# A change to a kernel

A Trainium2 kernel in raw Bass. Each change is traced through the code before it is run; then its result is given, and at the end why.

## The inputs

From the reference program:

~~~python
D_MODEL = 1024
BATCH = 1
SEQ = 1024
DEPTH = 2
GRID_W = 64
CTX_LEN = 256
HEAD_DIM = 64
ROPE_THETA = 10000.0
NORM_EPS = 1e-6
Q_BLOCK = 128
MIX_WIDTH = D_MODEL
A_HEADS = (MIX_WIDTH // 2) // (2 * HEAD_DIM)
A_QK = A_HEADS * 2 * HEAD_DIM
A_VDIM = 2 * HEAD_DIM
A_WIDTH = A_HEADS * A_VDIM
B_HEADS = (MIX_WIDTH // 2) // HEAD_DIM
B_WIDTH = B_HEADS * HEAD_DIM
NA_ROWS = 8
NA_COLS = 16
EVEN_IN = 2 * A_QK + A_WIDTH + 3 * B_WIDTH
C_HEADS = (MIX_WIDTH // 2) // HEAD_DIM
C_KV_HEADS = 2
C_REP = C_HEADS // C_KV_HEADS
C_Q = C_HEADS * HEAD_DIM
C_KV = C_KV_HEADS * HEAD_DIM
WINDOW = 128
D_HEADDIM = 64
D_INNER = MIX_WIDTH // 2
D_HEADS = D_INNER // D_HEADDIM
D_GROUPS = 2
D_HPG = D_HEADS // D_GROUPS
D_STATE = 128
D_CONV = 5
D_XBC = D_INNER + 2 * D_GROUPS * D_STATE
SSD_CHUNK = 128
ODD_IN = C_Q + 2 * C_KV + D_XBC + D_INNER + 2 * D_HEADS
N_EXPERTS = 16
EXPERT_FF = D_MODEL
CAPACITY_FACTOR = 2
~~~

The reference program's inputs, by name, type and shape:

~~~text
x: float32 [1, 1024, 1024]
c: float32 [1, 1024]
ctx: float32 [1, 256, 1024]
c_ctx: float32 [1024]
l0_w_mod: float32 [1024, 6144]
l0_b_mod: float32 [6144]
l0_g_pre_mix: float32 [1024]
l0_g_post_mix: float32 [1024]
l0_g_pre_ffn: float32 [1024]
l0_g_post_ffn: float32 [1024]
l0_w_in: float32 [1024, 3072]
l0_w_out: float32 [1024, 1024]
l0_lam_q1: float32 [64]
l0_lam_k1: float32 [64]
l0_lam_q2: float32 [64]
l0_lam_k2: float32 [64]
l0_subln_g: float32 [128]
l0_rpb: float32 [8, 15, 31]
l0_w_router: float32 [1024, 16]
l0_w_gate: float32 [16, 1024, 1024]
l0_w_up: float32 [16, 1024, 1024]
l0_w_down: float32 [16, 1024, 1024]
l1_w_mod: float32 [1024, 6144]
l1_b_mod: float32 [6144]
l1_g_pre_mix: float32 [1024]
l1_g_post_mix: float32 [1024]
l1_g_pre_ffn: float32 [1024]
l1_g_post_ffn: float32 [1024]
l1_w_in: float32 [1024, 2320]
l1_w_out: float32 [1024, 1024]
l1_sinks: float32 [8]
l1_conv_w: float32 [5, 1, 1024]
l1_conv_b: float32 [1024]
l1_a_log_f: float32 [8]
l1_a_log_b: float32 [8]
l1_dt_bias_f: float32 [8]
l1_dt_bias_b: float32 [8]
l1_d_skip: float32 [8]
l1_gnorm_g: float32 [512]
l1_w_router: float32 [1024, 16]
l1_w_gate: float32 [16, 1024, 1024]
l1_w_up: float32 [16, 1024, 1024]
l1_w_down: float32 [16, 1024, 1024]
~~~

## The kernel

This version passes the check below. Parts that the changes do not touch are left out, as marked.

~~~python
from contextlib import ExitStack
import math
import concourse.bass as bass
from concourse import mybir
F32 = mybir.dt.float32
I32 = mybir.dt.int32
U32 = mybir.dt.uint32
ALU = mybir.AluOpType
ACT = mybir.ActivationFunctionType
AX = mybir.AxisListType
P = 128
BANK = 512
D = 1024
KD = D // P
SEQ, CTX = 1024, 256
NTX, NTC = SEQ // P, CTX // P
NT = NTX + NTC
ROWS = SEQ + CTX
EPS = 1e-6
NEG = -1e30
E = 16
CAPX, CAPC = 2 * SEQ // E, 2 * CTX // E
HD = 64
START = 1
# ... lines 25 to 27 left out
    def __init__(self, nc, stack):
        self.nc, self.stack, self.ready, self.spent, self.count = nc, stack, [], [], 0
# ... lines 30 to 49 left out
    def __init__(self, nc, name):
        self.nc, self.name, self.stack, self.sems = nc, name, ExitStack(), []
    def __enter__(self):
        return self
    def sb(self, name, shape, dt=F32):
        return self.stack.enter_context(self.nc.sbuf_tensor(f"{self.name}_{name}", shape, dt))
    def ps(self, name, shape, dt=F32):
        return self.stack.enter_context(self.nc.psum_tensor(f"{self.name}_{name}_ps", shape, dt))
    def sem(self, name):
        s = Stage.signals.take()
        self.sems.append(s)
        return s
# ... lines 62 to 70 left out
    def __init__(self, nc, K, name, side=None):
        self.nc, self.K, self.name, self.side, self.stack = nc, K, name, side, ExitStack()
    def __enter__(self):
        return self
    def sb(self, name, shape, dt=F32):
        return self.stack.enter_context(self.nc.sbuf_tensor(f"{self.name}_{name}", shape, dt, side=self.side))
    def sem(self, name):
        return Stage.signals.take()
# ... lines 79 to 82 left out
    def __init__(self, eng, sem):
        self.eng, self.sem, self.before, self.base, self.n = eng, sem, 0, 0, 0
# ... lines 85 to 89 left out
        self.before, self.n, self.per = self.before + self.n, 0, per
# ... lines 91 to 95 left out
def after(eng, sem, value):
    if not isinstance(value, int) or value > 0:
        eng.wait_ge(sem, START + value)
# ... lines 99 to 102 left out
GROUPS = 4
# ... lines 104 to 109 left out
class ProjectAhead(Ahead):
    SLOTS = 4
    HALF = NT // 2
# ... lines 113 to 115 left out
        self.sources, self.g_pre = sources, g_pre
# ... lines 117 to 126 left out
    def load(self, sp):
        for i in range(2):
            sp.dma_start(self.xt[:, i], self.rows(self.ORDER[i])).then_inc(self.xt_in[i], 16)
        sp.dma_start(self.w[:, 0], self.w_rows[:, :, 0:BANK]).then_inc(self.w_sem[0], 16)
        for i in range(2, self.SLOTS):
            sp.dma_start(self.xt[:, i], self.rows(self.ORDER[i])).then_inc(self.xt_in[i], 16)
def modulation(nc, K, c, c_ctx, third, following):
    w_mod, b_mod, mod = third
# ... lines 135 to 141 left out
        turned = st.ps("turned", [P, GROUPS, P])
        cond_in, bias_in, exp_done, silu_done, acc_done, rows_done, turned_done, cleared, vec_done, step = (
            st.sem(n) for n in ("cond_in", "bias_in", "exp_done", "silu_done", "acc_done", "rows_done", "turned_done", "cleared", "vec_done", "step"))
# ... lines 145 to 198 left out
class RestOfModulation:
    SLOTS = 4
    def __init__(self, nc, st, K, rest, acc, name="mod", places=None, w_in=None):
        self.nc, self.rest, self.acc, self.gate = nc, rest, acc, K.gate
        self.steps = KD * len(rest)
# ... lines 204 to 209 left out
        self.bias_in, self.multiplied, self.added, self.stored = (st.sem(f"{name}_{n}") for n in ("bias_in", "multiplied", "added", "stored"))
        self.w_in = [st.sem(f"{name}_w_in{s}") for s in range(self.slots)] if w_in is None else w_in
    def load(self, eng, n):
        a, k = divmod(n, KD)
        if n >= self.slots:
            eng.wait_ge(self.multiplied, START + n - self.slots + 1)
        eng.dma_start(self.places[n % self.slots], self.rest[a][0][k * P:(k + 1) * P, :]).then_inc(self.w_in[n % self.slots], 16)
# ... lines 217 to 241 left out
    def __init__(self, nc, K, third):
        super().__init__(nc, K, "down_ahead")
        self.third = third
        self.wd = self.sb("wd", [P, 2, KD, BANK])
        flat = self.wd[:].rearrange("p h k n -> p (h k n)")
        self.places = [flat[:, s * THIRD:(s + 1) * THIRD] for s in range(RestOfModulation.SLOTS)]
        self.w_in = [self.sem(f"mod_w_in{s}") for s in range(len(self.places))]
    def load(self, eng):
        for n, place in enumerate(self.places):
            eng.dma_start(place, self.third[0][n * P:(n + 1) * P, :]).then_inc(self.w_in[n], 16)
# ... lines 252 to 257 left out
        sb, sem = self.sb, self.sem
# ... lines 259 to 263 left out
        self.rope_in, self.const_in, self.rope_done, self.t_done, self.t_out, self.dve_step, self.pool_step = (sem(n) for n in (
            "rope_in", "const_in", "rope_done", "t_done", "t_out", "dve_step", "pool_step"))
# ... lines 266 to 287 left out
        which, tiles = self.PREP[at]
# ... lines 289 to 296 left out
        which, tiles = self.PREP[at]
# ... lines 298 to 301 left out
def project(nc, K, begun, following, res, mod, w_in, proj, window_bias):
    ROUNDS = w_in.shape[1] // BANK
    SLOTS, ORDER, PAIRS = ProjectAhead.SLOTS, ProjectAhead.ORDER, ProjectAhead.HALF
    HALF, COLS = KD // 2, BANK // 2
# ... lines 306 to 309 left out
    with Stage(nc, "proj0") as st:
# ... lines 311 to 314 left out
        hT = st.sb("hT", [P, KD, ROWS])
# ... lines 316 to 320 left out
        X = [st.ps(f"x{s}", [P, BANK]) for s in range(2)]
        Z, W = st.ps("z", [P, BANK]), st.ps("w", [P, BANK])
        T = tp[0]
# ... lines 324 to 329 left out
        pool_step = st.sem("pool_step")
        stored = [st.sem(f"stored{s}") for s in range(2)]
# ... lines 332 to 335 left out
        def tokens(p, half):
            t = half * PAIRS + p
            return slice(t * P, (t + 1) * P)
# ... lines 339 to 389 left out
                def keep(b):
                    act.wait_ge(mm_done, START + b * STEPS + 1)
                    after(act, dve_out, 3 * b)
                    nc.scalar.activation(kept[:, 0], X[b % 2][:, left], ACT.Copy).then_inc(act_out, 1)
                    act.wait_ge(mm_done, START + b * STEPS + 2)
                    nc.scalar.activation(kept[:, 1], Z[:, left], ACT.Copy).then_inc(act_out, 1)
                    act.wait_ge(mm_done, START + b * STEPS + 3)
                    nc.scalar.activation(kept[:, 2], X[b % 2][:, left], ACT.Copy).then_inc(act_out, 1)
# ... lines 398 to 556 left out
        self.ident = stack.enter_context(nc.sbuf_tensor("ident", [P, P], F32))
# ... lines 558 to 561 left out
            filled = st.sem("filled")
# ... lines 563 to 581 left out
def differential_attention(nc, K, first, following, proj, layer_idx, out, rest):
# ... lines 583 to 587 left out
    SLOTS = 3
# ... lines 589 to 594 left out
        first, n = (0, NT) if t < NTX else (NTX, NTC)
# ... lines 596 to 604 left out
    with Stage(nc, "attn_a") as st:
# ... lines 606 to 624 left out
        S = [[st.ps(f"s{s}{m}", [P, BANK]) for m in range(2)] for s in range(2)]
        T = [st.ps(f"t{s}", [P, 4, P]) for s in range(2)]
        O = st.ps("o", [P, BANK])
        const_in, rope_done, t_done, t_out, q_in, k_in = first.const_in, first.rope_done, first.t_done, first.t_out, first.q_in, first.k_in
        (s_done, r_done, c_done, a_done, o_done, o_out, lam_sum, lam_exp, dve_step, pool_step) = (st.sem(n) for n in (
            "s_done r_done c_done a_done o_done o_out lam_sum lam_exp dve_step pool_step").split())
# ... lines 631 to 633 left out
        stored = [st.pool_sem(K, f"stored{s}") for s in range(2)]
# ... lines 635 to 702 left out
                def exp(n, m):
                    s, w = n % SLOTS, keys(n % NT)[1]
                    act.wait_ge(copied[m], START + chunk_at[n + 1])
                    if n >= SLOTS:
                        act.wait_ge(c_done, START + n - SLOTS + 1)
                    nc.scalar.activation(e[:, s, m, 0:w], e[:, s, m, 0:w], ACT.Exp, bias=nmx[:, s, m:m + 1], scale=-1.0,
                                         accum_out=sums[:, s, m:m + 1]).then_inc(exp_done[m], 1)
# ... lines 710 to 881 left out
    def __init__(self, nc, st, rpb, skewed, lines):
        self.nc, self.rpb, self.skewed, self.lines = nc, rpb, skewed, lines
        self.win = st.sb("win", [GRID, 2, 15 * GRID])
        self.mask = st.sb("mask", [GRID, GRID])
        self.zeroed, self.cleared, self.spread_done, self.masked, self.step = (
            st.sem(n) for n in ("zeroed", "cleared", "spread_done", "masked", "bias_step"))
        self.win_in, self.win_out = ([st.sem(f"{n}{s}") for s in range(2)] for n in ("win_in", "win_out"))
# ... lines 889 to 902 left out
        def load(h):
            if h >= 2:
                sp.wait_ge(self.win_out[h % 2], START + 16 * (h // 2))
            sp.dma_start(self.win[:, h % 2].rearrange("w (b c) -> w b c", c=GRID), skew[:, h * 15:(h + 1) * 15, 15:15 + GRID]).then_inc(self.win_in[h % 2], 16)
# ... lines 907 to 916 left out
        link = Link(pool, self.step)
        link(nc.gpsimd.memset(mask[:], 0.0))
        link(nc.gpsimd.affine_select(out=mask[:, 0:48], in_=mask[:, 0:48], compare_op=ALU.is_ge, fill=NEG,
                                     base=8, pattern=[[1, 48]], channel_multiplier=-1))
        link(nc.gpsimd.affine_select(out=mask[:, 16:64], in_=mask[:, 16:64], compare_op=ALU.is_ge, fill=NEG,
                                     base=7 - 16, pattern=[[-1, 48]], channel_multiplier=1))
# ... lines 923 to 928 left out
    def __init__(self, nc, K, proj):
        super().__init__(nc, K, "near_ahead")
        self.q, self.k = self.sb("q", [P, NT, P]), self.sb("k", [P, NT, P])
        self.qT, self.kT = self.sb("qT", [P, ROWS]), self.sb("kT", [P, ROWS])
        self.q_in, self.k_in = self.sem("q_in"), self.sem("k_in")
        self.rows = proj.rearrange("(t p) n -> p t n", p=P)
# ... lines 935 to 938 left out
    def __init__(self, nc, K, proj):
        super().__init__(nc, K, "band_ahead", side="right")
        self.q, self.k = self.sb("q", [P, NT, P]), self.sb("k", [P, NT, P])
        self.q_in, self.k_in = self.sem("q_in"), self.sem("k_in")
        self.rows = proj.rearrange("(t p) n -> p t n", p=P)
# ... lines 944 to 948 left out
    def __init__(self, nc, K, n, w_out, w_router, queries):
        super().__init__(nc, K, f"mix{n}_ahead", side="right")
        self.w_out, self.w_router = w_out, w_router
        self.turned = self.sb("turned", [P, KD // 2, queries])
        self.from_turned = range(4, 8) if n == 0 else range(0, 4)
        self.from_rows = range(0, 4) if n == 0 else range(4, 8)
        self.now = [k for k in range(KD) if n == 1 or k != 3]
        self.w = {k: self.sb(f"w{k}", [P, D]) for k in self.now}
        self.w_in = self.sem("w_in")
# ... lines 958 to 964 left out
    def load_weights(self, sp):
        for k in self.now:
            self.load_chunk(sp, k, self.w[k], self.w_in)
def local_attention(nc, K, kind, proj, lines=None, sinks=None, first=None, following=None):
# ... lines 969 to 975 left out
    SLOTS = 4
# ... lines 977 to 990 left out
        first, end = span(t)
# ... lines 992 to 1019 left out
    with Stage(nc, "attn_" + kind) as st:
# ... lines 1021 to 1036 left out
        S = [[st.ps(f"s{s}{m}", [P, BANK]) for m in range(2)] for s in range(2)]
        T = [st.ps(f"tr{s}", [P, 4, P]) for s in range(3)]
        O = st.ps("o", [P, 2, 2, P])
        (ready, s_done, r_done, rw_done, t_done, o_done, o_out, pool_step, dve_step, const_in) = (st.sem(n) for n in (
            "ready s_done r_done rw_done t_done o_done o_out pool_step dve_step const_in").split())
# ... lines 1042 to 1075 left out
        with nc.Block() as block:
# ... lines 1077 to 1161 left out
            def turned(eng, n, j):
# ... lines 1163 to 1166 left out
            def _(act):
                def exp(n, m):
# ... lines 1169 to 1278 left out
            def _(pe):
# ... lines 1280 to 1336 left out
                for n in range(ITEMS):
# ... lines 1338 to 1346 left out
                    turn_factor(n)
                    for which, tiles in prep_of(n):
# ... lines 1349 to 1355 stand in the diff
    PAIRS = tiles // 2
    SEQUENCE = [t for p in range(NTX // 2) for t in (p, p + NTX // 2)] + list(range(NTX, tiles))
    ORDER = list(first.from_turned) + list(first.from_rows)
    left, right = slice(0, BANK), slice(BANK, D)
    with Stage(nc, name) as st:
        turned, w, w_in = first.turned, dict(first.w), first.w_in
# ... lines 1362 to 1364 left out
        wr = st.sb("wr", [P, KD, E])
# ... lines 1366 to 1374 left out
        hT = st.sb("hT", [P, KD, P])
# ... lines 1376 to 1381 left out
        ms = st.sb("ms", [P, 2, 2])
        rs = st.sb("rs", [P, 2, 2])
# ... lines 1384 to 1402 stand in the diff
            return slice(SEQUENCE[n] * P, (SEQUENCE[n] + 1) * P)
        with nc.Block() as block:
            @block.sync
            def _(sp):
                def load(n):
                    slot, at = n % 2, tokens(n)
                    if n >= 2:
                        sp.wait_ge(to_done, START + n - 1)
                    sp.dma_start(ot[:, slot, :], mixed[at, ROWS0:ROWS0 + HALF * P]).then_inc(o_in[slot], 16)
# ... lines 1412 to 1425 left out
                sp.dma_start(gpost[:], row(g_post, D)).then_inc(vec_in, 16)
                sp.dma_start(g[:], columns(g_pre)).then_inc(vec_in, 16)
                load_residual(0)
                sp.dma_start(wr[:], first.w_router.rearrange("(k p) n -> p k n", p=P)).then_inc(wr_in, 16)
                load_residual(1)
                load(2)
                load(3)
                for n in range(2, tiles):
# ... lines 1434 to 1442 stand in the diff
                def rsqrt(n, which, done):
# ... lines 1444 to 1449 stand in the diff
                    pool.wait_ge(ms2, START + n + 1)
                    rsqrt(n, 1, rs2)
            @block.scalar
            def _(act):
                def keep(p, i, bank, step):
                    act.wait_ge(mm_done, START + STEPS * p + step + 1)
                    after(act, dve_out, 3 * p)
                    nc.scalar.activation(part[:, i], bank[:], ACT.Copy).then_inc(act_out, 1)
# ... lines 1458 to 1473 left out
                def scaled(n):
                    slot, at = n % 2, tokens(n)
                    act.wait_ge(rs2, START + n + 1)
                    if n >= 2:
                        act.wait_ge(n_out[slot], START + 16 * (n // 2))
                    nc.scalar.activation(xn[:, slot, :], xr[:, slot, :], ACT.Copy, scale=rs[:, slot, 1:2]).then_inc(xn_done, 1)
                    act.wait_ge(xn_done, START + n + 1)
                    act.dma_start(res[at, :], xr[:, slot, :]).then_inc(x_out[slot], 16)
                    act.dma_start(normed[at, :], xn[:, slot, :]).then_inc(n_out[slot], 16)
                def turned_normed(n):
                    cond = cond_of(n)
                    if n == 0:
                        act.wait_ge(vec_done, START + conds * 2)
                    act.wait_ge(tx_done, START + n + 1)
                    for k in range(4, KD):
                        a = nc.scalar.activation(hT[:, k, :], TX[1][:, k - 4, :], ACT.Identity, bias=shift[:, cond, k:k + 1],
                                                 scale=gain[:, cond, k:k + 1])
                    a.then_inc(ha, 1)
# ... lines 1492 to 1504 stand in the diff
                        turned_normed(a)
# ... lines 1506 to 1537 stand in the diff
                link = Link(dve, dve_step)
                top, low = [w[k] for k in ORDER[:HALF]], [w[k] for k in ORDER[HALF:]]
                def turned_rows(n):
# ... lines 1541 to 1544 left out
                    dve.sem_inc(o_out, 1)
# ... lines 1546 to 1582 left out
                def summed(n):
# ... lines 1584 to 1586 left out
                    dve.wait_ge(x_in[slot], START + 16 * (n // 2 + 1))
                    nc.vector.scalar_tensor_tensor(xr[:, slot, :], tmp[:], rs[:, slot, 0:1], xr[:, slot, :], ALU.mult, ALU.add).then_inc(x_done, 1)
                def turned_normed(n):
                    cond = cond_of(n)
                    dve.wait_ge(tx_done, START + n + 1)
                    for k in range(4):
# ... lines 1593 to 1609 stand in the diff
                turned_rows(1)
                row_sums(0)
# ... lines 1612 to 1615 left out
                column_sums(3)
                dve.wait_ge(vec_in, START + 16 * (3 * conds + 2))
                for c in range(conds):
                    nc.vector.scalar_tensor_tensor(gain[:, c, :], gain[:, c, :], 1.0, g[:], ALU.add, ALU.mult).then_inc(vec_done, 1)
                    nc.vector.tensor_tensor(gate[:, c, :], gate[:, c, :], gpost[:], ALU.mult).then_inc(vec_done, 1)
# ... lines 1621 to 1655 stand in the diff
            def _(pe):
                def turn_rows(n):
                    pe.wait_ge(o_in[n % 2], START + 16 * (n // 2 + 1))
# ... lines 1659 to 1708 left out
                    mm.then_inc(mm_done, 1)
                def turn_normed(n):
# ... lines 1711 to 1733 stand in the diff
                    step(p, 0)
                    if p:
                        turn_normed(a)
# ... lines 1737 to 1774 stand in the diff
        self.rval = st.sb("rval", [self.lanes, CAPX])
        self.ridf = st.sb("ridf", [self.lanes, CAPX])
        self.t = st.sb("t", [P, 6, E])
        self.first = st.sb("first", [P, E])
        self.weight = st.sb("weight", [P, E + 1])
        self.index = st.sb("index", [P, E + 1], I32)
        if with_ctx:
            self.strip = st.sb("strip", [P, 1])
            self.four = st.sb("four", [P, E])
            self.weight_c = st.sb("weight_c", [P, E + 1])
# ... lines 1785 to 1808 stand in the diff
            if j + 8 < CAPX:
                link(nc.vector.match_replace(work[:], val[:, j:j + 8], work[:], -1.0))
# ... lines 1811 to 1819 left out
        t, bank = self.t, self.bank
        first, second = self.lane(0), self.lane(1)
# ... lines 1822 to 1844 left out
class FrontAhead(Ahead):
    SLOTS = 3
    def __init__(self, nc, K, res, mod, last_mod, g_post, g_pre, w_in, conv_w, conv_b, a_logs, dt_biases):
        super().__init__(nc, K, "front_ahead", side="right")
        self.res, self.mod, self.last_mod, self.g_post, self.g_pre, self.conv_w, self.conv_b = res, mod, last_mod, g_post, g_pre, conv_w, conv_b
# ... lines 1850 to 1858 left out
        self.gate_in, self.vec_in, self.wk_in, self.cw_in, self.rate_in = (self.sem(n) for n in ("gate_in", "vec_in", "wk_in", "cw_in", "rate_in"))
        self.xt_in = [self.sem(f"xt_in{s}") for s in range(self.SLOTS)]
        self.w_sem = [self.sem(f"w_in{s}") for s in range(2)]
    def load(self, sp):
# ... lines 1863 to 1881 left out
class FinishAhead(Ahead):
    def __init__(self, nc, K, res, mod, g_post):
        super().__init__(nc, K, "finish_ahead", side="right")
        self.res, self.mod, self.g_post = res, mod, g_post
        self.x = self.sb("x", [P, NTX, D])
        self.gate, self.gpost = self.sb("gate", [P, D]), self.sb("gpost", [P, D])
        self.vec_in, self.x_in = self.sem("vec_in"), self.sem("x_in")
    def load(self, sp):
        sp.dma_start(self.gate[:], row(self.mod[0, 5 * D:6 * D], D)).then_inc(self.vec_in, 16)
# ... lines 1891 to 1903 stand in the diff
        wd = down.wd if down else st.sb("wd", [P, 2, KD, BANK])
# ... lines 1905 to 1916 left out
        TP = [st.ps(f"tp{h}", [P, 4, P]) for h in range(2)]
        Y = [st.ps(f"y{h}", [P, BANK]) for h in range(2)]
        conds = 2 if with_ctx else 1
        mods = 0
        if down:
            mods = 1
            gates_up = [w[:, h].rearrange("p k n -> p (k n)")[:, s * THIRD:(s + 1) * THIRD] for h in range(2) for w in (wg, wu) for s in range(2)]
            opening = RestOfModulation(nc, st, K, [down.third], Y[1], "opening", down.places, down.w_in)
# ... lines 1925 to 1933 left out
        if ends:
# ... lines 1935 to 1938 left out
            (gate_done, ms_done, rs_done, m_done, x_done, stored, row_done, row_ms, row_rs, row_gated, row_out, row_step) = (st.sem(n) for n in (
# ... lines 1940 to 1951 stand in the diff
        LC, YCS = P, 1
        def half_of(weights, e, h):
            return weights[bass.ds(e, 1), :, h * BANK:(h + 1) * BANK].rearrange("a (k p) n -> p (a k) n", p=P)
# ... lines 1955 to 1971 stand in the diff
                sp.dma_start(g[:], columns(g_pre)).then_inc(vec_in, 16)
# ... lines 1973 to 1989 stand in the diff
                        for n in range(h * HALF, (h + 1) * HALF):
                            closing.load(sp, n)
# ... lines 1992 to 2008 left out
            def _(pool):
                link = Link(pool, pool_step)
                def gather(e):
# ... lines 2012 to 2016 left out
                    pool.sem_inc(begun, 1)
                    pool.indirect_dma_start(xg[:], None, normed, bass.IndirectOffsetOnAxis(ap=ixg[:, 0:1], axis=0)).then_inc(g_done, 16)
                    if with_ctx:
                        pool.indirect_dma_start(xc[:], None, normed, bass.IndirectOffsetOnAxis(ap=ixgc[:, 0:1], axis=0)).then_inc(g_done, 16)
                def chosen(e):
                    link(nc.gpsimd.tensor_copy(ixs[:], choice.index[:, bass.ds(e, 1)]))
                    link(nc.gpsimd.tensor_copy(wt[:], choice.weight[:, bass.ds(e, 1)]))
                    if with_ctx:
# ... lines 2025 to 2036 stand in the diff
                        pool.sem_inc(begun, 1)
                        pool.indirect_dma_start(moe.rearrange("t (j c) -> (t j) c", j=4), bass.IndirectOffsetOnAxis(ap=ixsc[:, 0:1], axis=0), yc[:], None,
                                                compute_op=ALU.add).then_inc(s_done, 16)
                    pool.wait_ge(yv, START + e + mods + 1)
                    pool.wait_ge(ya, START + e + 1)
                    pool.sem_inc(begun, 1)
# ... lines 2043 to 2269 left out
class Kept:
    def __init__(self, nc, stack):
        def sb(name, shape):
            return stack.enter_context(nc.sbuf_tensor(f"kept_{name}", shape, F32))
        self.hT = sb("hT", [P, KD, ROWS])
# ... lines 2275 to 2279 left out
def front(nc, K, kept, first, res, proj, moe):
    SLOTS = FrontAhead.SLOTS
# ... lines 2282 to 2285 left out
    hT = kept.hT
    EARLY_M, EARLY_X = 7, 5
    with Stage(nc, "front") as st:
        xt, g, shift, gain, gpost, gate, wk, w, cw = (
            first.xt, first.g, first.shift, first.gain, first.gpost, first.gate, first.wk, first.w, first.cw)
        gate_in, vec_in, wk_in, cw_in, xt_in, w_sem = first.gate_in, first.vec_in, first.wk_in, first.cw_in, first.xt_in, first.w_sem
# ... lines 2292 to 2308 left out
        T = [tp[0][0], tp[0][1], tp[1][0]]
# ... lines 2310 to 2314 left out
        m_in, x_out = ([st.sem(f"{n}{t}") for t in range(NT)] for n in ("m_in", "x_out"))
        x_in = {t: st.sem(f"x_in{t}") for t in range(SLOTS, NT)}
# ... lines 2317 to 2322 left out
        stored = [st.sem(f"stored{s}") for s in range(4)]
# ... lines 2324 to 2326 left out
                def load(t):
                    sp.dma_start(m_of(t), moe[t * P:(t + 1) * P, :]).then_inc(m_in[t], 16)
                    if t >= SLOTS + EARLY_X:
                        sp.wait_ge(xn_done, START + t - SLOTS - EARLY_X + 1)
                        sp.wait_ge(x_out[t - SLOTS - EARLY_X], START + 16)
                    if t >= SLOTS:
                        sp.dma_start(x_of(t), res[t * P:(t + 1) * P, :]).then_inc(x_in[t], 16)
# ... lines 2334 to 2567 left out
def scan(nc, K, kept, w_in, proj, d_skip, gnorm_g, rope, out, following):
# ... lines 2569 to 2581 left out
    seen, ends = {}, {}
# ... lines 2583 to 2589 left out
    with Stage(nc, "scan") as st:
# ... lines 2591 to 2601 left out
        ex = st.sb("ex", [P, 2, H8, P])
# ... lines 2603 to 2618 left out
        ST, OF, YD, F = (st.ps(n, [P, BANK]) for n in ("st", "of", "yd", "f"))
# ... lines 2620 to 2646 left out
        with nc.Block() as block:
# ... lines 2648 to 2707 left out
            def _(act):
# ... lines 2709 to 2727 left out
                def filled(f):
# ... lines 2729 to 2763 left out
            def _(dve):
# ... lines 2765 to 2806 left out
                def normed(j):
# ... lines 2808 to 2891 left out
def trunk(nc, t, out):
    def dram(name, shape, dt=F32):
        return nc.dram_tensor(name, shape, dt, kind="Internal").ap()
    res = dram("res", (ROWS, D))
# ... lines 2896 to 2902 stand in the diff
    rope = (t["rope_cos"], t["rope_sin"])
    with ExitStack() as stack, nc.allow_non_contiguous_dma(reason="vectors are spread over the partitions, and weights read in column blocks"):
        Stage.signals = Signals(nc, stack)
        K = Constants(nc, stack)
        first, *rest = thirds([(t[f"l{n}_w_mod"], t[f"l{n}_b_mod"], mods[n]) for n in range(2)])
        for n in range(2):
            layer = {name[3:]: ap for name, ap in t.items() if name.startswith(f"l{n}_")}
            with_ctx = n == 0
            tiles = NT if with_ctx else NTX
            if n == 0:
# ... lines 2913 to 2920 left out
                mix_ahead = MixAhead(nc, K, n, layer["w_out"], layer["w_router"], ROWS)
                with near_ahead:
                    local_attention(nc, K, "near", projs[n], lines=lines, first=near_ahead, following=mix_ahead)
            else:
                with ExitStack() as shared:
                    kept = Kept(nc, shared)
                    with following:
                        front(nc, K, kept, following, res, projs[n], moe)
                    band_ahead = BandAhead(nc, K, projs[n])
                    scan(nc, K, kept, layer["w_in"], projs[n], layer["d_skip"], layer["gnorm_g"], rope, mixed, band_ahead)
                mix_ahead = MixAhead(nc, K, n, layer["w_out"], layer["w_router"], SEQ)
# ... lines 2932 to 2948 stand in the diff
_INS = (["x", "c", "ctx", "c_ctx"] + [f"l{n}_{name}" for n in range(2) for name in _COMMON]
# ... lines 2950 to 2970 left out
~~~

## The check

Each version is built for the chip and then run in the instruction-level simulator with its race detector on. The run must end, and the outputs must be finite and agree with the reference within bounds. A version can fail by a data race, a semaphore race, a deadlock, NaN or inf, wrong values, a read of memory that it has not written, or a refusal by the build. The simulator fills memory that was never written with NaN and refuses most reads of bytes that still belong to an earlier tile.

## Change 1, to the kernel above

~~~diff
--- before.py
+++ after.py
@@ -1349,7 +1349,7 @@
                         prepare(n // NQ + 1, which, tiles, turn_at[n + 1] - 1)
                     for j in range(turns):
                         weigh_values(n, j)
-def mix_out(nc, name, K, first, tiles, mixed, mod, g_post, g_pre, res, normed, affinity, down=None):
+def mix_out(nc, name, K, first, tiles, mixed, mod, g_post, g_pre, res, normed, moe, listed, down=None):
     HALF = KD // 2
     ROWS0 = first.from_rows[0] * P
     STEPS = 7
@@ -1384,19 +1384,27 @@
         nmx = st.sb("nmx", [P, 1])
         ex = st.sb("ex", [P, E])
         es = st.sb("es", [P, 1])
-        af = st.sb("af", [E, 2, P])
+        zero = st.sb("zero", [P, D])
+        strips = st.sb("strips", [P, P])
+        pick = st.sb("pick", [P, E])
         TO = st.ps("to", [P, HALF, P])
         TX = [st.ps(f"tx{h}", [P, 4, P]) for h in range(2)]
         X = [st.ps(f"x{s}", [P, BANK]) for s in range(2)]
         Z, W = st.ps("z", [P, BANK]), st.ps("w", [P, BANK])
         L = st.ps("l", [P, BANK])
         (wr_in, late_in, vec_in, vec_done, to_done, o_out, mm_done, act_out, dve_out, cols_done, sums_done, ms1, rs1, r_done, x_done, ms2, rs2, xn_done, tx_done, hv, ha,
-         l_done, mx_done, ex_done, aff_done, at_done, af_done, dve_step, pool_step) = (st.sem(n) for n in (
+         strips_done, strips_out, l_done, mx_done, ex_done, aff_done, at_done, af_done, filled, zeros_in, dve_step, pool_step) = (st.sem(n) for n in (
              "wr_in late_in vec_in vec_done to_done o_out mm_done act_out dve_out cols_done sums_done ms1 rs1 r_done x_done ms2 rs2 xn_done tx_done hv ha "
-             "l_done mx_done ex_done aff_done at_done af_done dve_step pool_step").split())
-        o_in, x_in, x_out, n_out, a_out = ([st.sem(f"{n}{s}") for s in range(2)] for n in ("o_in", "x_in", "x_out", "n_out", "a_out"))
+             "strips_done strips_out l_done mx_done ex_done aff_done at_done af_done filled zeros_in dve_step pool_step").split())
+        o_in, x_in, x_out, n_out = ([st.sem(f"{n}{s}") for s in range(2)] for n in ("o_in", "x_in", "x_out", "n_out"))
         conds = 2 if tiles == NT else 1
-        A = L
+        STRIPS = 4
+        rows_moe = tiles * P
+        def strip_of(j):
+            return slice(32 * j, 32 * j + E)
+        def listed_at(n):
+            group, tile = divmod(SEQUENCE[n], NTX // 2)
+            return listed.lane(group), slice(tile * P, (tile + 1) * P)
         def cond_of(n):
             return SEQUENCE[n] // NTX
         def tokens(n):
@@ -1434,9 +1442,14 @@
                     load_residual(n)
                     if n + 2 < tiles:
                         load(n + 2)
+                    if n == 3:
+                        sp.wait_ge(filled, START + 1)
+                        for t in range(rows_moe // P):
+                            sp.dma_start(moe[t * P:(t + 1) * P, :], zero[:]).then_inc(zeros_in, 16)
                     if n == 3 and down:
                         down.load(sp)
                 st.renew(sp)
+                sp.wait_ge(zeros_in, START + 16 * (rows_moe // P))
             @block.gpsimd
             def _(pool):
                 link = Link(pool, pool_step)
@@ -1444,6 +1457,8 @@
                     at = ms[:, n % 2, which:which + 1]
                     link(nc.gpsimd.tensor_tensor(at, at, K.eps[:, 0:1], ALU.add))
                     nc.gpsimd.tensor_tensor(rs[:, n % 2, which:which + 1], at, K.neg_half[:, 0:1], ALU.pow).then_inc(done, 1)
+                nc.gpsimd.memset(zero[:], 0.0).then_inc(filled, 1)
+                nc.gpsimd.memset(listed.work[:], -1.0).then_inc(filled, 1)
                 for n in range(tiles):
                     pool.wait_ge(ms1, START + n + 1)
                     rsqrt(n, 0, rs1)
@@ -1492,13 +1507,16 @@
                 def exp(n):
                     act.wait_ge(mx_done, START + n + 1)
                     nc.scalar.activation(ex[:], L[:, 0:E], ACT.Exp, bias=nmx[:], accum_out=es[:]).then_inc(ex_done, 1)
-                def store_affinity(n):
-                    act.wait_ge(af_done, START + n + 1)
-                    act.dma_start(affinity[:, tokens(n)], af[:, n % 2, :]).then_inc(a_out[n % 2], 16)
+                def copy_strips(n):
+                    act.wait_ge(strips_done, START + n + 1)
+                    after(act, l_done, n)
+                    nc.scalar.activation(strips[:], TX[1][:, 0, :], ACT.Copy).then_inc(strips_out, 1)
                 for p in range(PAIRS):
                     a, c = 2 * p - 2, 2 * p - 1
                     if p:
                         square_y(c)
+                        if p >= 2:
+                            exp(c - 2)
                         square_x(c)
                     keep(p, 0, X[p % 2], 0)
                     if p:
@@ -1506,32 +1524,31 @@
                         scaled(c)
                     keep(p, 1, Z, 2)
                     if p:
+                        copy_strips(a)
+                    keep(p, 2, X[p % 2], 3)
+                    if p:
                         exp(a)
                         turned_normed(c)
-                    keep(p, 2, X[p % 2], 3)
-                    if p:
-                        store_affinity(a)
                     square_y(a + 2)
-                    if p:
-                        exp(c)
                     square_x(a + 2)
                     if p:
-                        store_affinity(c)
+                        copy_strips(c)
                     last_quarter(p)
                     if p == PAIRS - 1:
                         square_y(c + 2)
                     scaled(a + 2)
                 a, c = tiles - 2, tiles - 1
+                exp(a - 1)
                 square_x(c)
                 turned_normed(a)
                 scaled(c)
+                copy_strips(a)
+                turned_normed(c)
                 exp(a)
-                turned_normed(c)
-                store_affinity(a)
+                copy_strips(c)
                 exp(c)
-                store_affinity(c)
                 for slot in range(2):
-                    for stored in (x_out, n_out, a_out):
+                    for stored in (x_out, n_out):
                         act.wait_ge(stored[slot], START + 16 * tiles // 2)
             @block.vector
             def _(dve):
@@ -1593,17 +1610,22 @@
                         v = nc.vector.tensor_scalar(hT[:, k, :], TX[0][:, k, :], gain[:, cond, k:k + 1], shift[:, cond, k:k + 1],
                                                     ALU.mult, ALU.add)
                     v.then_inc(hv, 1)
-                def affinities(n):
+                def largest(n):
                     dve.wait_ge(l_done, START + n + 1)
                     nc.vector.tensor_reduce(nmx[:], L[:, 0:E], AX.X, ALU.max, negate=True).then_inc(mx_done, 1)
+                def affinities(n):
                     dve.wait_ge(ex_done, START + n + 1)
                     link(nc.vector.reciprocal(es[:], es[:]))
                     nc.vector.tensor_scalar(ex[:], ex[:], es[:], None, ALU.mult).then_inc(aff_done, 1)
                 def turned_affinity(n):
+                    lane, at = listed_at(n)
+                    if n == 0:
+                        dve.wait_ge(filled, START + 2)
                     dve.wait_ge(at_done, START + n + 1)
-                    if n >= 2:
-                        dve.wait_ge(a_out[n % 2], START + 16 * (n // 2))
-                    nc.vector.tensor_copy(af[:, n % 2, :], A[0:E, P:2 * P]).then_inc(af_done, 1)
+                    nc.vector.tensor_copy(listed.work[lane, at], L[0:E, P:2 * P]).then_inc(af_done, 1)
+                link(nc.vector.tensor_tensor(pick[:], K.ident[:, 0:E], K.ident[:, 32:32 + E], ALU.add))
+                for j in range(2, STRIPS):
+                    link(nc.vector.tensor_tensor(pick[:], pick[:], K.ident[:, 32 * j:32 * j + E], ALU.add))
                 dve.wait_ge(w_in, START + 16 * (7 if w_late else 12))
                 column_sums(0)
                 turned_rows(0)
@@ -1621,35 +1643,44 @@
                 dve.wait_ge(vec_done, START + conds * 2)
                 for p in range(PAIRS):
                     a, c = 2 * p - 2, 2 * p - 1
+                    if p >= 2:
+                        largest(c - 2)
                     if p:
                         gated(c)
                         summed(c)
+                        if p >= 2:
+                            affinities(c - 2)
                         turned_normed(a)
                     quarter(p, 2 * p, left, W, 1, 0, 1)
+                    if p >= 2:
+                        turned_affinity(c - 2)
                     if p:
+                        largest(a)
                         affinities(a)
                         turned_normed(c)
-                        turned_affinity(a)
                     quarter(p, 2 * p, right, Z, 4, 2, 3)
                     if p + 1 < PAIRS:
                         turned_rows(2 * p + 2)
                     gated(2 * p)
                     if p:
-                        affinities(c)
+                        turned_affinity(a)
                     quarter(p, 2 * p + 1, right, X[p % 2], 5, 1, 3)
                     summed(2 * p)
-                    if p:
-                        turned_affinity(c)
                     if p + 1 < PAIRS:
                         turned_rows(2 * p + 3)
                         row_sums(p + 1)
                 a, c = tiles - 2, tiles - 1
+                largest(a - 1)
                 gated(c)
                 summed(c)
+                affinities(a - 1)
                 turned_normed(a)
+                turned_affinity(a - 1)
+                largest(a)
                 affinities(a)
                 turned_normed(c)
                 turned_affinity(a)
+                largest(c)
                 affinities(c)
                 turned_affinity(c)
             @block.tensor
@@ -1711,23 +1742,27 @@
                     pe.wait_ge(xn_done, START + n + 1)
                     if n >= 1:
                         pe.wait_ge(hv, START + n)
-                        pe.wait_ge(ha, START + n)
+                        pe.wait_ge(strips_out, START + n)
                     for k in range(KD):
                         mm = nc.tensor.transpose(TX[k // 4][:, k % 4, :], xn[:, n % 2, k * P:(k + 1) * P], K.ident[:])
                     mm.then_inc(tx_done, 1)
                 def logits(n):
                     if n == 0:
                         pe.wait_ge(wr_in, START + 16)
+                        pe.wait_ge(vec_done, START + conds * 2)
                     pe.wait_ge(hv, START + n + 1)
                     pe.wait_ge(ha, START + n + 1)
+                    for k in range(KD):
+                        mm = nc.tensor.matmul(TX[1][strip_of(k % STRIPS), 0, :], wr[:, k, :], hT[:, k, :], start=(k < STRIPS), stop=(k >= KD - STRIPS))
+                    mm.then_inc(strips_done, 1)
+                def sum_strips(n):
+                    pe.wait_ge(strips_out, START + n + 1)
                     if n >= 1:
                         pe.wait_ge(af_done, START + n)
-                    for k in range(KD):
-                        mm = nc.tensor.matmul(L[:, 0:E], hT[:, k, :], wr[:, k, :], start=(k == 0), stop=(k == KD - 1))
-                    mm.then_inc(l_done, 1)
+                    nc.tensor.matmul(L[:, 0:E], strips[:], pick[:], start=True, stop=True).then_inc(l_done, 1)
                 def turn_affinity(n):
                     pe.wait_ge(aff_done, START + n + 1)
-                    nc.tensor.transpose(A[0:E, P:2 * P], ex[:], K.ident[:]).then_inc(at_done, 1)
+                    nc.tensor.transpose(L[0:E, P:2 * P], ex[:], K.ident[:]).then_inc(at_done, 1)
                 turn_rows(0)
                 for p in range(PAIRS):
                     a, c = 2 * p - 2, 2 * p - 1
@@ -1737,38 +1772,52 @@
                     else:
                         turn_rows(1)
                     step(p, 1)
+                    if p >= 2:
+                        turn_affinity(c - 2)
                     step(p, 2)
                     if p:
                         logits(a)
-                        turn_normed(c)
                     step(p, 3)
                     if p:
-                        turn_affinity(a)
+                        sum_strips(a)
+                        turn_normed(c)
                     step(p, 4)
                     if p:
-                        logits(c)
+                        turn_affinity(a)
                     if p + 1 < PAIRS:
                         turn_rows(2 * p + 2)
                     step(p, 5)
                     if p:
-                        turn_affinity(c)
+                        logits(c)
                     if p + 1 < PAIRS:
                         turn_rows(2 * p + 3)
                     step(p, 6)
+                    if p:
+                        sum_strips(c)
                 a, c = tiles - 2, tiles - 1
                 turn_normed(a)
+                turn_affinity(a - 1)
                 logits(a)
+                sum_strips(a)
                 turn_normed(c)
+                logits(c)
                 turn_affinity(a)
-                logits(c)
+                sum_strips(c)
                 turn_affinity(c)
-class Choice:
+class Listed(Ahead):
     HALF = SEQ // 2
     LANES = 32
-    def __init__(self, nc, st, K, with_ctx, affinity, bank):
-        self.nc, self.K, self.with_ctx, self.affinity = nc, K, with_ctx, affinity
+    def __init__(self, nc, K, n, with_ctx):
+        super().__init__(nc, K, f"listed{n}")
         self.lanes = (2 if with_ctx else 1) * self.LANES + E
-        self.work = st.sb("work", [self.lanes, self.HALF])
+        self.work = self.sb("work", [self.lanes, self.HALF])
+    def lane(self, group):
+        return slice(group * self.LANES, group * self.LANES + E)
+class Choice:
+    HALF = Listed.HALF
+    def __init__(self, nc, st, K, with_ctx, listed, bank):
+        self.nc, self.K, self.with_ctx = nc, K, with_ctx
+        self.lanes, self.work, self.lane = listed.lanes, listed.work, listed.lane
         self.val = st.sb("val", [self.lanes, CAPX])
         self.idx = st.sb("idx", [self.lanes, CAPX], U32)
         self.idf = st.sb("idf", [self.lanes, CAPX])
@@ -1785,24 +1834,12 @@
             self.index_c = st.sb("index_c", [P, E + 1], I32)
             self.index_four = st.sb("index_four", [P, E + 1], I32)
         self.bank = bank[:].rearrange("p a b -> p (a b)")[:, 0:4 * self.lanes].rearrange("p (a n) -> p a n", a=4)
-        self.a_in, self.padded, self.sorted, self.turned, self.chosen, self.weighed = (
-            st.sem(n) for n in ("a_in", "padded", "sorted", "turned", "chosen", "weighed"))
-    def lane(self, group):
-        return slice(group * self.LANES, group * self.LANES + E)
-    def load(self, sp):
-        sp.wait_ge(self.padded, START + 1)
-        for h in range(2):
-            sp.dma_start(self.work[self.lane(h), :], self.affinity[:, h * self.HALF:(h + 1) * self.HALF]).then_inc(self.a_in, 16)
-        if self.with_ctx:
-            sp.dma_start(self.work[self.lane(2), 0:CTX], self.affinity[:, SEQ:ROWS]).then_inc(self.a_in, 16)
+        self.sorted, self.turned, self.chosen, self.weighed = (st.sem(n) for n in ("sorted", "turned", "chosen", "weighed"))
     def begin(self, dve, link):
-        link(self.nc.vector.memset(self.work[:], -1.0))
-        dve.sem_inc(self.padded, 1)
         for j in range(4 if self.with_ctx else 0):
             link(self.nc.vector.memset(self.strip[j * CAPC:(j + 1) * CAPC, :], float(j)))
     def select(self, dve, link):
         nc, work, val, idx, idf = self.nc, self.work, self.val, self.idx, self.idf
-        dve.wait_ge(self.a_in, START + 16 * (3 if self.with_ctx else 2))
         for j in range(0, CAPX, 8):
             link(nc.vector.max(val[:, j:j + 8], work[:]))
             link(nc.vector.max_index(idx[:, j:j + 8], val[:, j:j + 8], work[:]))
@@ -1891,13 +1928,12 @@
         sp.dma_start(self.gpost[:], row(self.g_post, D)).then_inc(self.vec_in, 16)
         for t in range(NTX):
             sp.dma_start(self.x[:, t, :], self.res[t * P:(t + 1) * P, :]).then_inc(self.x_in, 16)
-def experts(nc, name, K, with_ctx, affinity, normed, mod, g_pre, w_gate, w_up, w_down, moe, following, out=None, down=None, last_third=None):
+def experts(nc, name, K, with_ctx, listed, normed, mod, g_pre, w_gate, w_up, w_down, moe, following, out=None, down=None, last_third=None):
     N = CAPX + (CAPC if with_ctx else 0)
     HALF = 4
     M_SLOTS = 4
     BEHIND = 2
     ends = out is not None
-    rows_out = ROWS if with_ctx else SEQ
     with Stage(nc, name) as st:
         wg = st.sb("wg", [P, 2, KD, BANK])
         wu = st.sb("wu", [P, 2, KD, BANK])
@@ -1940,12 +1976,12 @@
                 "gate_done ms_done rs_done m_done x_done stored row_done row_ms row_rs row_gated row_out row_step").split())
             m_in = [st.sem(f"m_in{s}") for s in range(M_SLOTS)]
             rows_in, placed = st.pool_sem(K, "rows_in"), st.pool_sem(K, "placed")
-        (vec_in, vec_done, zeroed, zeros_in, ixs_in, tp_done, xv, xa, xcd, gu_done, sil_done, hid_done,
+        (vec_in, vec_done, ixs_in, tp_done, xv, xa, xcd, gu_done, sil_done, hid_done,
          y_done, yv, ya, yc_done, yc_out, act_step, dve_step) = (st.sem(n) for n in (
-             "vec_in vec_done zeroed zeros_in ixs_in tp_done xv xa xcd gu_done sil_done hid_done "
+             "vec_in vec_done ixs_in tp_done xv xa xcd gu_done sil_done hid_done "
              "y_done yv ya yc_done yc_out act_step dve_step").split())
         begun, pool_step = st.sem("begun"), st.sem("pool_step")
-        choice = Choice(nc, st, K, with_ctx, affinity, TP[0])
+        choice = Choice(nc, st, K, with_ctx, listed, TP[0])
         g_done, s_done = st.pool_sem(K, "g_done"), st.pool_sem(K, "s_done")
         w_in = {n: [st.sem(f"{n}_in{h}") for h in range(2)] for n in ("wg", "wu", "wd")}
         IX = 32 if with_ctx else 16
@@ -1955,17 +1991,15 @@
         with nc.Block() as block:
             @block.sync
             def _(sp):
-                def load_weights(e):
+                def load_gates_up(e):
                     for h in range(2):
                         sp.wait_ge(gu_done, START + e * 8 + HALF * (h + 1))
                         sp.dma_start(wg[:, h], half_of(w_gate, e, h)).then_inc(w_in["wg"][h], 16)
                         sp.dma_start(wu[:, h], half_of(w_up, e, h)).then_inc(w_in["wu"][h], 16)
-                    if down and isinstance(e, int):
-                        sp.wait_ge(opening.multiplied, START + opening.steps)
+                def load_down(e):
                     for h in range(2):
                         sp.wait_ge(y_done, START + e * 2 + (2 if with_ctx else h + 1))
                         sp.dma_start(wd[:, h], half_of(w_down, e, h)).then_inc(w_in["wd"][h], 16)
-                choice.load(sp)
                 for c in range(conds):
                     sp.dma_start(shift[:, c, :], columns(mod[c, 3 * D:4 * D])).then_inc(vec_in, 16)
                     sp.dma_start(gain[:, c, :], columns(mod[c, 4 * D:5 * D])).then_inc(vec_in, 16)
@@ -1973,17 +2007,16 @@
                 if down:
                     for n in range(opening.slots, opening.steps):
                         opening.load(sp, n)
-                sp.wait_ge(zeroed, START + 1)
-                for t in range(rows_out // P):
-                    sp.dma_start(moe[t * P:(t + 1) * P, :], y[:]).then_inc(zeros_in, 16)
-                load_weights(0)
-                if ends:
-                    following.load(sp)
+                load_gates_up(0)
                 if down:
+                    sp.wait_ge(opening.multiplied, START + opening.steps)
                     opening.store(sp)
-                    following.load(sp)
+                sp.wait_ge(tp_done, START + 1)
+                load_down(0)
+                following.load(sp)
                 with sp.Fori(0, E - 1) as e:
-                    load_weights(e + 1)
+                    load_gates_up(e + 1)
+                    load_down(e + 1)
                 if not ends:
                     for h in range(2):
                         sp.wait_ge(gu_done, START + E * KD + HALF * (h + 1))
@@ -2025,12 +2058,9 @@
                         link(nc.gpsimd.tensor_copy(ixsc[:], choice.index_four[:, bass.ds(e, 1)]))
                         link(nc.gpsimd.tensor_copy(wtc[:], choice.weight_c[0:LC, bass.ds(e, 1)]))
                     pool.sem_inc(ixs_in, 1)
-                pool.wait_ge(vec_done, START + 1)
-                nc.gpsimd.memset(y[:], 0.0).then_inc(zeroed, 1)
                 pool.wait_ge(choice.chosen, START + 1)
                 gather(0)
                 pool.wait_ge(choice.weighed, START + 1)
-                pool.wait_ge(zeros_in, START + 16 * (rows_out // P))
                 def scatter(e):
                     if with_ctx:
                         pool.wait_ge(yc_out, START + e * YCS + YCS)
@@ -2896,7 +2926,6 @@
     normed = dram("normed", (ROWS, D))
     mixed = dram("mixed", (ROWS, D))
     moe = dram("moe", (ROWS, D))
-    affinity = dram("affinity", (E, ROWS))
     mods = [dram(f"mod{n}", (2, 6 * D)) for n in range(2)]
     projs = [dram(f"proj{n}", (ROWS, t[f"l{n}_w_in"].shape[1])) for n in range(2)]
     skewed, lines = dram("skewed", (GRID * (BIASES * LINE + 1),)), dram("lines", (GRID, BIASES * GRID))
@@ -2932,17 +2961,18 @@
                 local_attention(nc, K, "band", projs[n], sinks=layer["sinks"], first=band_ahead, following=mix_ahead)
             with ExitStack() as over:
                 down = over.enter_context(DownAhead(nc, K, rest[2])) if with_ctx else None
+                listed = over.enter_context(Listed(nc, K, n, with_ctx))
                 with ExitStack() as aheads:
                     if n == 1:
                         aheads.enter_context(band_ahead)
                     aheads.enter_context(mix_ahead)
-                    mix_out(nc, f"mix{n}", K, mix_ahead, tiles, mixed, mods[n], layer["g_post_mix"], layer["g_pre_ffn"], res, normed, affinity, down)
+                    mix_out(nc, f"mix{n}", K, mix_ahead, tiles, mixed, mods[n], layer["g_post_mix"], layer["g_pre_ffn"], res, normed, moe, listed, down)
                 if n == 0:
                     following = FrontAhead(nc, K, res, mods[1], mods[0], layer["g_post_ffn"], *(t[f"l1_{v}"] for v in ("g_pre_mix", "w_in", "conv_w", "conv_b")),
                                            (t["l1_a_log_f"], t["l1_a_log_b"]), (t["l1_dt_bias_f"], t["l1_dt_bias_b"]))
                 else:
                     following = FinishAhead(nc, K, res, mods[n], layer["g_post_ffn"])
-                experts(nc, f"experts{n}", K, with_ctx, affinity, normed, mods[n], layer["g_pre_ffn"],
+                experts(nc, f"experts{n}", K, with_ctx, listed, normed, mods[n], layer["g_pre_ffn"],
                         layer["w_gate"], layer["w_up"], layer["w_down"], moe, following, None if with_ctx else out[0], down, rest[3])
 _COMMON = ["w_mod", "b_mod", "g_pre_mix", "g_post_mix", "g_pre_ffn", "g_post_ffn", "w_in", "w_out",
            "w_router", "w_gate", "w_up", "w_down"]
~~~

### Trace

1. Hunks in order.
- `mix_out` takes `moe, listed` in place of `affinity`.
- `af`, `a_out` and alias `A` go. New SBUF: `zero` [128,1024], `strips` [128,128], `pick` [128,16]. New semaphores: `strips_done`, `strips_out`, `filled`, `zeros_in`. New helpers: `strip_of`, `listed_at`.
- Sync: at n == 3, waits `filled` 1 and stores `zero` to `moe`; waits `zeros_in` after `st.renew(sp)`.
- GpSimd: memsets `zero` and `listed.work`, each incrementing `filled`.
- ScalarE: `store_affinity` goes; `copy_strips` copies `TX[1][:, 0, :]` to `strips`; `exp` calls move.
- VectorE: `largest` split from `affinities`; `turned_affinity` writes `listed.work`; `pick` built from `K.ident`; calls reordered.
- TensorE: `turn_normed` waits `strips_out` in place of `ha`; `logits` writes strips into `TX[1]`; `sum_strips` writes `L`; calls reordered.
- `Listed` owns `work`; `Choice` loses `load`, `a_in`, `padded` and its memset.
- `experts`: zeroing, `zeroed`, `zeros_in` go; weight loads split; new wait on `tp_done`.
- `trunk`: `affinity` goes, `listed` enters `over`.

2. Operands of `logits`. lhsT `wr[:, k, :]` is [128,16], rhs `hT[:, k, :]` is [128,128], so the output is [16,128]. `strip_of` gives partitions 0-15, 32-47, 64-79, 96-111. The Trainium skill, "TensorE: Matmul & The Clock Gate", puts an output's column tile at its start partition, one of 0/32/64/96; all four starts are in that set. k = 0..3 carry `start=True`, k = 4..7 accumulate. The Trainium skill, "PSUM — Partial Sum Buffer", states that `first_mm` clears bits over the bank only in the quadrants written, and that groups in different quadrants are independent. Each strip has a quadrant to itself, so strip j holds chunks j and j+4.

3. Does `copy_strips` read unwritten PSUM? It reads all 128 partitions of `TX[1][:, 0, :]`, while `logits` writes 64. The others were written by `turn_normed(n)`: `transpose(TX[k // 4][:, k % 4, :], ...)` at k = 4 fills them under the same name, with finite values. `pick` adds `ident` columns 0, 32, 64, 96 onward, so `pick[r, e]` is 1 for r in {e, 32+e, 64+e, 96+e}. Rows 16-31 and their like meet zeros. `matmul(L[:, 0:E], strips[:], pick[:])` gives [128 tokens, 16], the sum over all eight chunks.

4. The bank of `TX[1]`, tile n. `turn_normed(n)` writes and raises `tx_done` n+1. ScalarE `turned_normed(n)` reads and raises `ha` n+1. `logits(n)` waits `ha` n+1 and `hv` n+1, then raises `strips_done` n+1. `copy_strips(n)` waits for it and raises `strips_out` n+1. `turn_normed(n+1)` waits `strips_out` n+1, which implies `ha` n+1, so the dropped wait is covered. Who keeps `hT` from being rewritten under `logits(n)`? Both writers wait `tx_done` n+2, raised by transposes that started after `strips_out` n+1, hence after `strips_done` n+1.

5. `strips`. `after(act, l_done, n)` holds `copy_strips(n)` until `sum_strips(n-1)` completes; at n = 0 no wait is needed. `sum_strips(n)` waits `strips_out` n+1.

6. `pick`. Three linked adds open VectorE's stream; inputs all start at partition 0. `logits(0)` waits `vec_done` `conds * 2`, raised by later VectorE instructions, and `sum_strips(0)` follows. The body of `Link.__call__` is left out; in `affinities` it stands between a write of `es` and its read, the same role as here.

7. `L`, `nmx`, `ex`, `es`. Chain for tile n: `l_done` → `largest` → `mx_done` → `exp` → `ex_done` → `affinities` → `aff_done` → `turn_affinity` → `at_done` → `turned_affinity` → `af_done` n+1, which `sum_strips(n+1)` waits for. One engine touches the bank at a time, and `exp(n+1)` cannot overwrite `ex` or `es` before tile n has finished with them.

8. Call counts, tiles = 10, PAIRS = 5. `exp`: p=1 gives 0; p=2 gives 1, 2; p=3 gives 3, 4; p=4 gives 5, 6; the tail gives 7, 8, 9. `largest`, `affinities`, `turned_affinity`, `turn_affinity` run the same sequence. `logits`, `sum_strips`, `copy_strips` run a, c per trip (0,1 … 6,7), then 8, 9. With tiles = 8 the tail has a-1 = 5, and p=3 ends on 4. Every counter rises by one per tile in order.

9. Is there a cycle? Trip p=2, a=2, c=3.
- `largest(1)` needs `sum_strips(1)`, last in TensorE's trip 1; that needs `copy_strips(1)` and `turned_affinity(0)`, both in trip 1.
- `exp(1)` follows `square_y(3)`; VectorE runs `largest(1)` before `gated(3)`, `summed(3)`, and `affinities(1)` after them; `exp(1)` precedes `square_x(3)`.
- TensorE `turn_affinity(1)` follows step 1; VectorE `turned_affinity(1)` follows the `quarter` on `W`, step 1.
- `logits(2)`, after step 2, needs `turned_normed(2)` on both engines, placed earlier. `copy_strips(2)` follows `keep` of step 2. Step 3 reuses `X`, released by `keep(p, 0, ...)`.
- `sum_strips(2)`, `largest(2)`, then `exp(2)` after `keep` of step 3; `turn_normed(3)` needs `scaled(3)`, `strips_out` 3, `hv` 3, all earlier.
- `turn_affinity(2)` follows step 4 and needs `affinities(2)`, ahead of the step-4 `quarter`. `turned_affinity(2)` follows `turned_rows(6)`, but TensorE issues `turn_affinity(2)` before `turn_rows(6)`.
- `logits(3)` follows step 5; `copy_strips(3)` follows `square_x(4)`, which needs `summed(4)` after the step-5 `quarter`. `last_quarter` follows it and takes the remaining step 6; `sum_strips(3)` comes after step 6, so step 6 does not wait on the copy.
- Tail: TensorE `logits(9)` precedes `turn_affinity(8)`; it needs VectorE `turned_normed(9)`, placed before `turned_affinity(8)`, and ScalarE's, placed before `exp(8)`. VectorE reaches it only after `affinities(8)`, which needs `exp(8)`. ScalarE `turned_normed(9)` needs `turn_normed(9)`, which needs `hv` 9, `strips_out` 9 and `scaled(9)`, none behind `exp(8)`. `exp(8)` then runs, and the chain unwinds.
The bodies of `step`, `quarter`, `last_quarter`, `gated` are left out; the printed waits form no cycle.

10. `listed.work`. `SEQUENCE` is 0,4,1,5,2,6,3,7,8,9; divmod by 4 gives (0,0), (1,0), (0,1) … (1,3), (2,0), (2,1). Lanes 0-15, 32-47, 64-79, columns up to 512 and 256 for context, as the removed DMAs placed them; `lanes` is 80. The copy reads PSUM partitions 0-15 and writes from 32 or 64. The Trainium skill, "VectorE: DVE Perf Modes", models an output start quadrant of its own and reports a refusal only for differing SBUF inputs; this copy has one input, in PSUM. `dve.wait_ge(filled, START + 2)` orders the -1 fill first. `select` reads in the next stage.

11. `filled` 1. Both increments come from GpSimd in program order: value 1 belongs to the `zero` memset, value 2 to both. Can the second finish first? `zero` spans all eight cores, and each core takes the instructions in order, so the 80-partition memset's cores have done their share of the first; idle cores also signal in queue order.

12. Removed waits. `zeros_in` guarded the scatter-adds; the wait now ends `mix_out`'s sync queue at 160 or 128, one semaphore waited only at its total. For layer 1, `front` read `moe` three stages earlier. `y` loses its memset; its writers in `experts` are left out, and `yv`, `ya` precede the scatter. `load_down(0)` follows `opening.multiplied`, which frees `down.wd`. `tp_done` 1 and the stage exit and `renew` code are left out; `wd` is needed only after the transposes that raise it.

13. Space. Growth is 4096 + 512 + 64 + 2048 − 1024 bytes per partition; the total cannot be formed. No PSUM tensor is added.

14. No fault follows from the printed lines. The riskiest new access is the reuse of `TX[1]` by `logits` and the full-height read in `copy_strips`, closed by `pe.wait_ge(ha, START + n + 1)` and `pe.wait_ge(strips_out, START + n)`. Remaining risks are a refusal of the 16-wide output at partition 96 or of space, then the shared `filled` count. The forecast is a pass.

Verdict before the run: it passes the check (chance of passing: 66 in 100).

### Result

The version passed the check. It also gave the right result on a Trainium2 chip.

## Why change 1 passed

A near version failed with a data race:

~~~text
PsumBankConflict: PSUM bank conflict (core 0): DVE READ(mix0_l_ps) and the earlier Activation READ(mix0_l_ps) both use PSUM bank 7, partitions 0-31, and nothing orders them: the earlier instruction is Activation instruction #808 and engine DVE is only synchronized with Activation instructions through #806.
Prior Instruction I-10175 : ACT Activation wait:S[signal46]>=2 out=[dt.float32@mix0_strips_set:[[128, 128], [1, 128]]] in=[dt.float32@mix0_l_ps_set+256:[[512, 128], [1, 128]], 0, 1, 0] func=ActivationFunctionType.Copy  update:S[signal45]++1
[cut]
~~~

From that version to this one (the hunks that bear on the fault; 7 others are left out):

~~~diff
--- before.py
+++ after.py
@@ -1511,9 +1511,11 @@
                     act.wait_ge(strips_done, START + n + 1)
                     after(act, l_done, n)
-                    nc.scalar.activation(strips[:], L[:, 2 * P:3 * P], ACT.Copy).then_inc(strips_out, 1)
+                    nc.scalar.activation(strips[:], TX[1][:, 0, :], ACT.Copy).then_inc(strips_out, 1)
                 for p in range(PAIRS):
                     a, c = 2 * p - 2, 2 * p - 1
                     if p:
                         square_y(c)
+                        if p >= 2:
+                            exp(c - 2)
                         square_x(c)
                     keep(p, 0, X[p % 2], 0)
@@ -1736,5 +1743,5 @@
                     if n >= 1:
                         pe.wait_ge(hv, START + n)
-                        pe.wait_ge(ha, START + n)
+                        pe.wait_ge(strips_out, START + n)
                     for k in range(KD):
                         mm = nc.tensor.transpose(TX[k // 4][:, k % 4, :], xn[:, n % 2, k * P:(k + 1) * P], K.ident[:])
@@ -1743,10 +1750,9 @@
                     if n == 0:
                         pe.wait_ge(wr_in, START + 16)
-                        pe.wait_ge(vec_done, START + conds * 2 + 2)
+                        pe.wait_ge(vec_done, START + conds * 2)
                     pe.wait_ge(hv, START + n + 1)
                     pe.wait_ge(ha, START + n + 1)
-                    after(pe, strips_out, n)
                     for k in range(KD):
-                        mm = nc.tensor.matmul(L[strip_of(k % STRIPS), 2 * P:3 * P], wr[:, k, :], hT[:, k, :], start=(k < STRIPS), stop=(k >= KD - STRIPS))
+                        mm = nc.tensor.matmul(TX[1][strip_of(k % STRIPS), 0, :], wr[:, k, :], hT[:, k, :], start=(k < STRIPS), stop=(k >= KD - STRIPS))
                     mm.then_inc(strips_done, 1)
                 def sum_strips(n):
@@ -1767,30 +1773,32 @@
                         turn_rows(1)
                     step(p, 1)
+                    if p >= 2:
+                        turn_affinity(c - 2)
                     step(p, 2)
                     if p:
                         logits(a)
-                        turn_normed(c)
                     step(p, 3)
                     if p:
                         sum_strips(a)
+                        turn_normed(c)
                     step(p, 4)
                     if p:
                         turn_affinity(a)
-                        logits(c)
                     if p + 1 < PAIRS:
                         turn_rows(2 * p + 2)
                     step(p, 5)
                     if p:
-                        sum_strips(c)
+                        logits(c)
                     if p + 1 < PAIRS:
                         turn_rows(2 * p + 3)
                     step(p, 6)
                     if p:
-                        turn_affinity(c)
+                        sum_strips(c)
                 a, c = tiles - 2, tiles - 1
                 turn_normed(a)
+                turn_affinity(a - 1)
                 logits(a)
+                sum_strips(a)
                 turn_normed(c)
-                sum_strips(a)
                 logits(c)
                 turn_affinity(a)
~~~

The weak place was where the router strips live in PSUM. The message and the Trainium skill, "PSUM — Partial Sum Buffer", give the same rule: two engines on one bank and quadrant must be ordered, read against read and at different columns too.

The near version kept the strips in `L[:, 2 * P:3 * P]`. I-10175 is `copy_strips` reading offset 256 of `mix0_l_ps`, likely for tile 1: at tile 0 every VectorE read of `L` follows `l_done`, hence `strips_out`. The message as cut does not name the VectorE read; it is likely `turned_affinity(0)` on `L[0:E, P:2 * P]`. TensorE issued `turn_affinity(a)` and then `logits(c)`, and `logits` had no wait on `af_done`. One reader waited for `at_done`, the other for `strips_done` and `l_done`, neither for the other. That version on a chip: not run.

This version writes and reads the strips in `TX[1][..., 0, :]`, 512 bytes per partition of `TX[1]`, whose 2048 bytes per partition make a bank of its own. `logits` waits for `ha` n+1, and `pe.wait_ge(strips_out, START + n)` in `turn_normed` holds the next transposes until the copy ends. `L` keeps one chain, closed per tile by `pe.wait_ge(af_done, START + n)` in `sum_strips`. The kernel before the change had that same `af_done` wait in `logits`, ahead of every write of logits into `L`.

The trace in hindsight. The forecast was right. Steps 4 and 7 decided it: the chain on `TX[1]` and the single chain on `L`, the bank where the near version broke.

Step 9 rested on left-out bodies (`step`, `quarter`, `last_quarter`, `square_x`); "takes the remaining step 6" was a guess. Steps 6 and 12 rested on the left-out `Link` body, stage exit and `tp_done` code.

The result settles that the build accepts the 16-wide output at partition 96 and the added space, and that the checker accepts the shared `filled` count. The chip run gave right values, including the copy into partitions 32 and 64.

To carry over. When a change puts a new intermediate into PSUM, list every engine that reads or writes that bank and quadrant, not just those columns, and follow the waits across neighbouring tiles until each pair, reads included, is ordered.
